# Two-layer block of S5, gated-linear and retention heads with state outputs

A Trainium2 kernel in raw Bass, and a series of changes to it. Each change is traced through the code, then its result is given.

For each of `DEPTH` layers the kernel normalises `x`, multiplies it by `NCH` projection chunks, runs S5, gated-linear and retention heads, and adds `KT` output chunks back into `x`. SP loads each weight chunk as two halves into a ring of four `wring` slots; Scalar copies a half to `w_hi`, Pool writes the remainder to `w_lo`, and the Tensor engine forms three products per tile in PSUM banks `pr`. Scalar or Vector evacuates each bank, and `ring_free` lets a bank be written again only after the use three places earlier has been read. Constants lie side by side in `cs` and arrive in parts, each with its own `cst_in` semaphore. All order between engines comes from counted semaphores; `step` attaches an increment to an instruction and `settle` waits for the engine's own last one.

## The inputs

The reference program's inputs, by name, type and shape:

~~~text
x_prompt: float32 [1, 256, 1024]
x_sample: float32 [8, 1, 1024]
state_s5_re: float32 [2, 8, 16, 64]
state_s5_im: float32 [2, 8, 16, 64]
state_hgrn: float32 [2, 8, 4, 64, 64]
state_gla: float32 [2, 8, 4, 32, 64]
state_ret: float32 [2, 8, 4, 32, 64]
norm_w: float32 [2, 1024]
final_norm_w: float32 [1024]
w_in: float32 [2, 1024, 3088]
w_out: float32 [2, 1024, 1024]
s5_lam_re: float32 [2, 16, 64]
s5_lam_im: float32 [2, 16, 64]
s5_log_step: float32 [2, 16]
s5_b_re: float32 [2, 16, 64, 16]
s5_b_im: float32 [2, 16, 64, 16]
s5_c_re: float32 [2, 16, 16, 64]
s5_c_im: float32 [2, 16, 16, 64]
s5_d: float32 [2, 256]
s5_w_glu: float32 [2, 256, 256]
hgrn_lb_logits: float32 [2, 256]
hgrn_norm_w: float32 [2, 256]
gla_w_gate_up: float32 [2, 16, 128]
gla_b_gate: float32 [2, 128]
gla_norm_w: float32 [2, 256]
ret_norm_w: float32 [2, 256]
~~~

## The kernel

This version passes the check below. Parts that the changes do not touch are left out, as marked.

~~~python
from contextlib import ExitStack
import numpy as np
import concourse.bass as bass
from concourse import mybir
F32 = mybir.dt.float32
I32 = mybir.dt.int32
F32R = mybir.dt.float32r
ALU = mybir.AluOpType
ACT = mybir.ActivationFunctionType
P = 128
DEPTH = 2
D = 1024
KT = D // P
TP = 256
NS = 8
TT = TP + NS
NCH = 25
NZ = 8
NP = NCH - NZ
BL = 32
NB = TP // BL
NL = 5
SL = 4
SC = TP // SL
S5T = 8
NPW = SL + 1
KH = KT // 2
RING = 4
WSLOTS = 4
A_LO_POOL = (0, 1, 2, 3)
A_LO_DVE = (4, 5, 6, 7)
EPS = 1e-6
LN2_HI, LN2_LO = 0.693359375, -2.12194440e-4
MAGIC = 12582912.0
TWO_PI = 6.283185
GELU_A, GELU_C = 0.044715, 0.7978845608028654
(C_F0, C_F1, C_LR, C_Q0, C_Q1, C_GQ, C_GK, C_I0, C_I1, C_GV0, C_GV1,
 C_RQ, C_RK, C_RV0, C_RV1, C_U0, C_U1) = range(NP)
CHUNKS = [768, 896, 2048, 512, 640, 1536, 1664, 1024, 1152, 1792, 1920, 2320, 2448, 2576, 2704, 0, 128,
          256, 384, 1280, 1408, 2064, 2192, 2832, 2960]
(Q_NORM, Q_FINAL, Q_LOGIT, Q_GLAB, Q_HEADG, Q_S5D, Q_LR, Q_LI, Q_LS, Q_END) = np.cumsum(
    [0, DEPTH * KT, KT, DEPTH * 2, DEPTH, DEPTH * 6, DEPTH * S5T, DEPTH * S5T, DEPTH * S5T,
     DEPTH * S5T]).tolist()
_CW = [("m64", 2), ("m32", 4), ("m32q", 4), ("m2", 2), ("gamma", 1), ("mult", NPW + SC),
       ("reset", 3 * TT), ("ident", P), ("rot", P),
       ("cos", TT), ("sin", TT), ("kdec", TP), ("decay", 4 * TP),
       ("pair", P), ("sel_a", P), ("sel_b", P), ("mean64", P), ("rev", P), ("eye64", 64)]
CST_PARTS = ("m64", "reset", "cos")
CW = {}
_at = 0
for _n, _w in _CW:
    CW[_n] = (_at, _at + _w)
    _at += _w
CN = _at
CST_AT = [CW[_n][0] for _n in CST_PARTS] + [CN]
def constants():
# ... lines 57 to 73 left out
    t["eye64"] = (p[:, None] % 64 == np.arange(64)[None, :]) * 64.0
    t["m64"] = (p[:, None] // 64 == np.arange(2)[None, :]) * 1.0
    t["m32"] = (p[:, None] // 32 == np.arange(4)[None, :]) * 1.0
    t["m32q"] = t["m32"] * 32 ** -0.5
# ... lines 78 to 81 left out
    t["mult"] = np.tile(np.concatenate([np.arange(NPW), np.arange(SC)])[None, :], (P, 1))
    pos = np.arange(TT)
    t["reset"] = np.tile(np.where(pos < TP, pos % BL != 0, 0)[None, :], (P, 3))
# ... lines 85 to 100 left out
def build(nc, xt, w_in, w_out, par_d, s5m, w_glu, w_up, s5_in, hg_in, gla_in, ret_in, cst, msk,
          y_out, s5p_out, hgp_out, glap_out, retp_out, s5s_out, hgs_out, glas_out, rets_out):
    with ExitStack() as ctx:
        def sb(name, *shape, dt=F32):
            return ctx.enter_context(nc.sbuf_tensor(name, [P, *shape], dt))
        def sem(name):
            return ctx.enter_context(nc.semaphore(name))
# ... lines 108 to 156 left out
        LS = DEPTH * S5T
# ... lines 158 to 184 left out
        NY = S5T * (NS + SC)
# ... lines 186 to 190 left out
        pr = [ctx.enter_context(nc.psum_tensor(f"pr{i}", [P, 512], F32)) for i in range(3)]
        wk = ctx.enter_context(nc.psum_tensor("wk", [P, 5, 512], F32))
        def c(name):
            return cs[:, CW[name][0]:CW[name][1]]
        x_in = [sem(f"x_in{i}") for i in range(2)]
        par_in, small_in = sem("par_in"), sem("small_in")
        cst_in = [sem(f"cst_in{i}") for i in range(3)]
        w_in_sem = [sem(f"w_slot{i}") for i in range(RING)]
        wup_in, angles_ready = sem("wup_in"), sem("angles_ready")
        wg_in = sem("wg_in")
        s5m_in = sem("s5m_in")
        state_out = sem("state_out")
        s5s_used, s5f_ready, r2_used = (sem(n) for n in ("s5s_used", "s5f_ready", "r2_used"))
        ss_in = sem("ss_in")
        out_sem = sem("out_sem")
        sum_ready, diag_used = sem("sum_ready"), sem("diag_used")
        whi_ready, wlo_ready, half_done = sem("whi_ready"), sem("wlo_ready"), sem("half_done")
        ahi_ready, alo_pool, alo_dve = sem("ahi_ready"), sem("alo_pool"), sem("alo_dve")
        ms_done, proj_done, lrup_done, s5v_done, diag_done, lvl_done, tr_done, kv_done = (
            sem(n) for n in ("ms_done", "proj_done", "lrup_done", "s5v_done", "diag_done", "lvl_done", "tr_done", "kv_done"))
        rot_done, rsc_done, y_done, vb_done, o_done, rst_done, so_done, glu_done = (
            sem(n) for n in ("rot_done", "rsc_done", "y_done", "vb_done", "o_done", "rst_done", "so_done", "glu_done"))
        mean_done, var_done, out_done, gtr_done, kt_done = (
            sem(n) for n in ("mean_done", "var_done", "out_done", "gtr_done", "kt_done"))
        act_step, sq_ready, rstd_ready, chunk_evac, l_ready, k3_ready, eb_ready, lexp_ready, tr_evac = (
            sem(n) for n in ("act_step", "sq_ready", "rstd_ready", "chunk_evac", "l_ready", "k3_ready", "eb_ready", "lexp_ready", "tr_evac"))
        gtr_evac, sin_ready, y_evac, tanh_ready, glu_tanh, osq_ready, ors_ready, lb_act, lb2_act = (
            sem(n) for n in ("gtr_evac", "sin_ready", "y_evac", "tanh_ready", "glu_tanh", "osq_ready", "ors_ready", "lb_act", "lb2_act"))
        dve_step, h_ready, t_ready, ls_ready, b_ready, de_ready, ld_ready, ql_ready, att_ready, lvl_used = (
            sem(n) for n in ("dve_step", "h_ready", "t_ready", "ls_ready", "b_ready", "de_ready", "ld_ready", "ql_ready", "att_ready", "lvl_used"))
        lb_ready, ph_ready, tab_ready, tmat_ready, u_ready, s5v_used, s_ready, ke_ready, qv_ready = (
            sem(n) for n in ("lb_ready", "ph_ready", "tab_ready", "tmat_ready", "u_ready", "s5v_used", "s_ready", "ke_ready", "qv_ready"))
        s3_ready, rqm_ready, attr_ready, kvb_ready, ss_ready, tin_ready, yg_ready, qm_ready, vb_used, ym_ready = (
            sem(n) for n in ("s3_ready", "rqm_ready", "attr_ready", "kvb_ready", "ss_ready", "tin_ready", "yg_ready", "qm_ready", "vb_used", "ym_ready"))
        o_ready, mean_used, mix_ready, out_used, fin_ready, st_ready, lm_ready, zero_ready = (
            sem(n) for n in ("o_ready", "mean_used", "mix_ready", "out_used", "fin_ready", "st_ready", "lm_ready", "zero_ready"))
        pool_step, bb_ready, ca_ready, fs_ready, vd_ready, q4_ready, s5s_part, set_ready = (
            sem(n) for n in ("pool_step", "bb_ready", "ca_ready", "fs_ready", "vd_ready", "q4_ready", "s5s_part", "set_ready"))
        def chain(eng, steps):
            last = [None, {}]
            def step(ins, signal=None):
                s = signal if signal is not None else steps
                n = last[1].get(s.name, 0) + 1
                last[1][s.name] = n
                ins.then_inc(s, 1)
                last[0] = (s, n)
            def settle():
                eng.wait_ge(*last[0])
            return step, settle
        def par(col, n=1):
            return parm[:, col:col + n]
        def qrt(ap, q):
            return ap[32 * q:32 * q + 32]
        USES = NCH + 2 + 6 + KT
        def ring_free(eng, layer, i):
            i -= 3
            if i < 0:
                layer, i = layer - 1, i + USES
            if layer < 0:
                return
            if i < NCH:
                eng.wait_ge(chunk_evac, layer * NCH + i + 1)
            elif i < NCH + 2:
                eng.wait_ge(mean_used, layer * 2 + i - NCH + 1)
            elif i < NCH + 8:
                t = i - NCH - 2
                eng.wait_ge(ors_ready, layer * 8 + t + (1 if t < 4 else 2))
            else:
                eng.wait_ge(out_used, layer * KT + i - NCH - 8 + 1)
        def half_used(eng, j):
            if j < 0:
                return
            before, i = divmod(j // 2, NCH + KT)
            if j % 2 == 0:
                eng.wait_ge(half_done, j // 2 + 1)
            elif i < NCH:
                eng.wait_ge(proj_done, before * NCH + i + 1)
            else:
                eng.wait_ge(out_done, before * KT + i - NCH + 1)
        def part_ready(eng, n, k):
            if k in A_LO_DVE:
                eng.wait_ge(alo_dve, n * len(A_LO_DVE) + A_LO_DVE.index(k) + 1)
            else:
                eng.wait_ge(alo_pool, n * len(A_LO_POOL) + A_LO_POOL.index(k) + 1)
        def ring_bank(layer, i):
            return pr[(layer * USES + i) % 3]
        block = ctx.enter_context(nc.Block())
        @block.sync
        def _(sp):
            def const(i):
                part = slice(CST_AT[i], CST_AT[i + 1])
                sp.dma_start(cs[:, part], cst[:, part]).then_inc(cst_in[i], 16)
            for i in range(2):
                half = slice(KT // 2 * i, KT // 2 * (i + 1))
                sp.dma_start(x[:, half, :], xt[:, half, :]).then_inc(x_in[i], 16)
            use = 0
            def chunk(src):
                nonlocal use
                for half in (slice(0, KH), slice(KH, KT)):
                    if use >= RING:
                        sp.wait_ge(wlo_ready, use - RING + 1)
                    sp.dma_start(wring[:, use % RING, :, :], src[:, half]).then_inc(w_in_sem[use % RING], 16)
                    use += 1
            for layer in range(DEPTH):
                for i in range(NCH):
                    chunk(w_in[layer, i])
                    if layer == 0 and i == 1:
                        sp.dma_start(wup[0:16, :, :], w_up).then_inc(wup_in, 16)
                        sp.dma_start(s5m_t[:, :, :, :], s5m[0]).then_inc(s5m_in, 16)
                    if layer == 0 and i == 2:
                        const(1)
                    if layer == 0 and i == 4:
                        sp.dma_start(s5i[:, :, :, :, :], s5_in).then_inc(small_in, 16)
                        sp.dma_start(masks[:, :, :], msk).then_inc(small_in, 16)
                        const(2)
                    if i == 8:
                        if layer:
                            sp.wait_ge(state_out, 16 * 8 * layer)
                            sp.wait_ge(so_done, layer)
                            sp.wait_ge(glu_done, layer)
                        sp.dma_start(wg[:, :, :, :], w_glu[layer]).then_inc(wg_in, 16)
                        sp.dma_start(ss[:, 0:2, :, :], hg_in[layer]).then_inc(ss_in, 16)
                        sp.dma_start(ss[:, 2, :, :], gla_in[layer]).then_inc(ss_in, 16)
                        sp.dma_start(ss[:, 3, :, :], ret_in[layer]).then_inc(ss_in, 16)
                for i in range(KT):
                    chunk(w_out[layer, i])
                    if i == 0 and layer + 1 < DEPTH:
                        sp.wait_ge(bb_ready, layer + 1)
                        sp.wait_ge(ca_ready, layer + 1)
                        sp.dma_start(s5m_t[:, :, :, :], s5m[layer + 1]).then_inc(s5m_in, 16)
                    if i == 4:
                        sp.wait_ge(s5f_ready, layer + 1)
                        sp.wait_ge(s3_ready, layer + 1)
                        sp.wait_ge(ss_ready, layer + 1)
                        sp.wait_ge(st_ready, layer + 1)
                    if i >= 4:
                        states = ((s5p_out[layer], s5f[:, :, :]), (s5s_out[layer], s5n[:, :, :, :]),
                                  (hgp_out[layer], s3[:, 0:2, NB, :]), (glap_out[layer], s3[:, 2, NB, :]),
                                  (retp_out[layer], retf[:, :]), (hgs_out[layer], ss[:, 0:2, :, :]),
                                  (glas_out[layer], ss[:, 2, :, :]), (rets_out[layer], ss[:, 3, :, :]))
                        for dst, src in states[2 * (i - 4):2 * (i - 4) + 2]:
                            sp.dma_start(dst, src).then_inc(state_out, 16)
            sp.wait_ge(state_out, 16 * 8 * DEPTH)
            for k in range(0, KT, 2):
                sp.wait_ge(fin_ready, k + 2)
                sp.dma_start(y_out[:, k:k + 2, :], h[:, k:k + 2, :]).then_inc(out_sem, 16)
            sp.wait_ge(out_sem, 16 * KT // 2)
        @block.tensor
        def _(pe):
            use = [0]
            def product(layer, i, done, operand):
                ring_free(pe, layer, i)
                for half in range(2):
                    slot = use[0] % WSLOTS
                    use[0] += 1
                    pe.wait_ge(wlo_ready, use[0])
                    for n in range(KH):
                        k = KH * half + n
                        if operand is not None:
                            part_ready(pe, operand, k)
                        for p, (w, a) in enumerate(((w_hi, a_hi), (w_hi, a_lo), (w_lo, a_hi))):
                            mm = nc.tensor.matmul(ring_bank(layer, i)[:, 0:TT], w[:, slot, n, :], a[:, k, :],
                                                  start=(k == 0 and p == 0), stop=(k == KT - 1 and p == 2))
                    mm.then_inc(done if half else half_done, 1)
            def mean_square(n):
                if n:
                    pe.wait_ge(sum_ready, n)
                    nc.tensor.matmul(wk[:, 0, 0:TT], ones_d[:, :], h[:, 0, :], start=True, stop=False)
                    pe.wait_ge(sq_ready, n * KT + KT)
                    nc.tensor.matmul(wk[:, 0, 0:TT], ones_d[:, :], h[:, KT - 1, :], start=False, stop=True).then_inc(ms_done, 1)
                    return
                for k in range(KT):
                    pe.wait_ge(sq_ready, k + 1)
                    mm = nc.tensor.matmul(wk[:, 0, 0:TT], ones_d[:, :], h[:, k, :], start=(k == 0), stop=(k == KT - 1))
                mm.then_inc(ms_done, 1)
            def project(layer, i):
                product(layer, i, proj_done, 2 * layer if i == 0 else None)
            def low_rank(layer):
                pe.wait_ge(chunk_evac, layer * NCH + C_LR + 1)
                if layer == 0:
                    pe.wait_ge(wup_in, 16)
                nc.tensor.matmul(wk[:, 1, 0:TT], wup[0:16, layer, :], lr_t[0:16, :], start=True, stop=True)\
                    .then_inc(lrup_done, 1)
            def s5_turn(layer):
# ... lines 375 to 390 left out
            def s5_inputs(layer):
                pe.wait_ge(u_ready, layer + 1)
                pe.wait_ge(gtr_evac, layer * 4 + 4)
                for n in range(2):
                    for s in range(S5T):
                        a = (NS + SC) * (s % 4)
                        mm = nc.tensor.matmul(wk[:, 2 * n + s // 4, a:a + NS + SC], gtr[:, n, s, :], ub[:, s, 0:NS + SC],
                                              start=True, stop=True)
                mm.then_inc(s5v_done, 1)
            def s5_outputs(layer, n):
# ... lines 401 to 406 left out
                for s in range(4 * n, 4 * n + 4):
                    dst = wk[:, 4, 72 * (s - 4 * n):72 * (s - 4 * n) + 72]
                    nc.tensor.matmul(dst, tmat[:, s, :], ub[:, s, NS:], start=True, stop=False)
                    nc.tensor.matmul(dst, ca_re[:, s, 1:NPW, :].rearrange("p j c -> p (j c)"), sr[:, s, :],
                                     start=False, stop=False)
                    mm = nc.tensor.matmul(dst, ca_im[:, s, 1:NPW, :].rearrange("p j c -> p (j c)"), si[:, s, :],
                                          start=False, stop=True)
                mm.then_inc(y_done, 1)
            def diagonal(layer):
                pe.wait_ge(qv_ready, layer + 1)
                pe.wait_ge(lvl_used, layer * NL + NL)
                if layer == 0:
                    pe.wait_ge(cst_in[2], 16)
                for t in range(2):
                    nc.tensor.matmul(wk[:, t, 0:TP], c("mean64"), qk[:, t, 0:TP], start=True, stop=True)
                    mm = nc.tensor.matmul(wk[:, t, TP:2 * TP], c("pair")[64 * t:64 * t + 64, :], qk[64 * t:64 * t + 64, 2, 0:TP], start=True, stop=True)
                mm.then_inc(diag_done, 1)
            def level(layer, n):
                pe.wait_ge(ql_ready, layer * NL + n + 1)
                if n >= 2:
                    pe.wait_ge(lvl_used, layer * NL + n - 1)
                bank = 2 * (n % 2)
                for blk in range(2):
                    S, T = slice(P * blk, P * blk + P), slice(64 * blk, 64 * blk + 64)
                    for t in range(2):
                        a = P * (2 * t + blk)
                        nc.tensor.matmul(wk[:, bank, a:a + P], dl[n % 3][:, t, S], ql[n % 2][:, 2 * t:2 * t + 2, T],
                                         start=True, stop=True)
                    mm = nc.tensor.matmul(wk[:, bank + 1, TP * blk:TP * blk + TP], dl[n % 3][:, 2, S], ql[n % 2][:, 4:8, T],
                                          start=True, stop=True)
                mm.then_inc(lvl_done, 1)
            def turn(layer, r, tiles):
                if r:
                    pe.wait_ge(tr_evac, layer * 6 + r)
                else:
                    if layer:
                        pe.wait_ge(o_ready, layer * 4)
                for n, t in enumerate(tiles):
                    mm = nc.tensor.transpose(wk[:, 4, P * n:P * n + P], t, c("ident"))
                mm.then_inc(tr_done, 1)
# ... lines 447 to 479 left out
            def sample_v(layer, n):
                pe.wait_ge(vd_ready, layer * 3 + n + 1)
                if n == 0:
                    pe.wait_ge(s5v_used, layer + 1)
                    for t in range(2):
                        mm = nc.tensor.matmul(wk[:, t, :], c("mean64"), vd[:, t, :], start=True, stop=True)
                else:
                    for t in range(2):
                        mm = nc.tensor.matmul(wk[:, 1 + n, :], c(("sel_a", "sel_b")[t]), vd[:, t, :],
                                              start=(t == 0), stop=(t == 1))
                mm.then_inc(vb_done, 1)
# ... lines 491 to 510 left out
            def ret_outputs(layer):
                for t in range(2):
                    for hh in range(2):
                        rows = slice(64 * hh, 64 * hh + 64)
                        nc.tensor.matmul(wk[rows, 2, TP * t:TP * t + TP], vt[:, 0, 4 + t, rows], attr[:, 2 * t + hh, 0:TP],
                                         start=(t == 0), stop=False, skip_group_check=True)
                        mm = nc.tensor.matmul(wk[rows, 2, TP * t + P:TP * t + TP], vt[:, 1, 4 + t, rows],
                                              attr[:, 2 * t + hh, TP:384], start=False, stop=(t == 1), skip_group_check=True)
                mm.then_inc(o_done, 1)
                for blk in range(2):
                    mm = nc.tensor.matmul(wk[:, 3, 0:TP], krt[:, blk, :],
                                          vt[:, blk, 4:6, :].rearrange("p a c -> p (a c)"), start=(blk == 0), stop=(blk == 1))
                mm.then_inc(rst_done, 1)
            def sample_outputs(layer):
                pe.wait_ge(ss_ready, layer + 1)
                pe.wait_ge(q4_ready, layer + 1)
                pe.wait_ge(y_evac, layer * 2 + 2)
                for t in range(2):
                    for b in range(NS):
                        a = 2 * (NS * t + b)
                        nc.tensor.matmul(wk[0:64, 4, a:a + 2], ss[:, t, b, :], qs_hg[:, t, b, :], start=True, stop=True)
                for n in range(2):
                    for b in range(NS):
                        a = 32 + 4 * (NS * n + b)
                        mm = nc.tensor.matmul(wk[0:64, 4, a:a + 4], ss[:, 2 + n, b, :], qs_gr[:, n, b, :], start=True, stop=True)
                mm.then_inc(so_done, 1)
            def glu_gate(layer):
                pe.wait_ge(yg_ready, layer + 1)
                pe.wait_ge(wg_in, 16 * (layer + 1))
                pe.wait_ge(o_ready, layer * 4 + 2)
                for m in range(2):
                    for k in range(2):
                        mm = nc.tensor.matmul(wk[:, m, 0:TT], wg[:, k, m, :], yg[:, k, :],
                                              start=(k == 0), stop=(k == 1))
                mm.then_inc(glu_done, 1)
            def ret_means(layer):
                pe.wait_ge(o_ready, layer * 4 + 4)
                for t in range(2):
                    i = NCH + t
                    ring_free(pe, layer, i)
                    nc.tensor.matmul(ring_bank(layer, i)[:, 0:TT], c("mean64"), o[:, 4 + t, :], start=True, stop=True)\
                        .then_inc(mean_done, 1)
            def head_norms(layer):
                for t in range(6):
                    i = NCH + 2 + t
                    ring_free(pe, layer, i)
                    pe.wait_ge(osq_ready, layer * 2 + (1 if t < 4 else 2))
                    nc.tensor.matmul(ring_bank(layer, i)[:, 0:TT], c("mean64"), osq[:, t, :], start=True, stop=True)\
                        .then_inc(var_done, 1)
            def project_out(layer, m):
                product(layer, NCH + 8 + m, out_done, 2 * layer + 1 if m == 0 else None)
            pe.wait_ge(zero_ready, 1)
            for layer in range(DEPTH):
                mean_square(layer)
                for i in range(NCH - 1):
                    project(layer, i)
                    if i == C_Q0:
                        low_rank(layer)
                    if C_I1 <= i < C_I1 + NL:
                        level(layer, i - C_I1)
                    if i == C_GV0:
                        pe.wait_ge(ke_ready, layer + 1)
                        turn(layer, 0, [ke[:, t, 0:P] for t in range(3)])
                    if i == C_GV1:
                        turn(layer, 1, [ke[:, t, P:TP] for t in range(3)])
                    if i == C_RQ:
                        turn(layer, 2, [v[:, t, P * b:P * b + P] for b in range(2) for t in range(2)])
                    if i == C_RK:
                        turn(layer, 3, [v[:, 2 + t, P * b:P * b + P] for b in range(2) for t in range(2)])
# ... lines 580 to 604 left out
                gated_outputs(layer, 0)
                s5_outputs(layer, 1)
                gated_outputs(layer, 1)
                ret_outputs(layer)
                sample_outputs(layer)
                project(layer, NCH - 1)
                ret_means(layer)
                glu_gate(layer)
                head_norms(layer)
                for m in range(KT):
                    project_out(layer, m)
            mean_square(DEPTH)
        @block.scalar
        def _(act):
            step, settle = chain(act, act_step)
            fn = nc.scalar.activation
            def use_logs():
                nc.scalar.preload_act_table_set("natural_log_exp_and_others")
            def use_silu():
                nc.scalar.preload_act_table_set("silu_and_others")
            def rsqrt_of(src, dst, signal):
                step(fn(dst, src, ACT.Ln, bias=EPS))
                settle()
                step(fn(dst, dst, ACT.Exp, scale=-0.5), signal)
            def norm(n):
                for k in range(KT):
                    if n == 0 and k % (KT // 2) == 0:
                        act.wait_ge(x_in[2 * k // KT], 16)
                    if n:
                        act.wait_ge(out_used, (n - 1) * KT + k + 1)
                    step(fn(h[:, k, :], x[:, k, :], ACT.Square), sq_ready)
                    if n and k < KT - 1:
                        split_weights((n - 1) * (NCH + KT) + NCH + k + 2)
                act.wait_ge(ms_done, n + 1)
                if n:
                    act.wait_ge(h_ready, n * KT)
                rsqrt_of(wk[:, 0, 0:TT], rstd, rstd_ready)
                if n:
                    split_weights(n * (NCH + KT) + 1)
            def split_weights(chunk):
                if chunk >= DEPTH * (NCH + KT):
                    return
                for j in (2 * chunk, 2 * chunk + 1):
                    act.wait_ge(w_in_sem[j % RING], 16 * (j // RING + 1))
                    half_used(act, j - WSLOTS)
                    step(fn(w_hi[:, j % WSLOTS, :, :], wring[:, j % RING, :, :], ACT.Copy), whi_ready)
            def split_operand(n, tiles=range(KT)):
                for k in tiles:
                    if n % 2 == 0:
                        act.wait_ge(h_ready, n // 2 * KT + k + 1)
                        if n and k == 0:
                            act.wait_ge(out_done, n // 2 * KT)
                    else:
                        act.wait_ge(mix_ready, n // 2 * KT + k + 1)
                        if k == 0:
                            act.wait_ge(proj_done, (n // 2 + 1) * NCH)
                    step(fn(a_hi[:, k, :], zs[:, k, :], ACT.Copy), ahi_ready)
            def evac(layer, i, dst):
                act.wait_ge(proj_done, layer * NCH + i + 1)
                m = dst.shape[0]
                step(fn(dst, ring_bank(layer, i)[0:m, 0:TT], ACT.Copy), chunk_evac)
                split_weights(layer * (NCH + KT) + i + 2)
            def sines(s, c):
                step(fn(s[:, :, :], s[:, :, :], ACT.Sin, scale=TWO_PI))
                step(fn(c[:, :, :], c[:, :, :], ACT.Sin, scale=TWO_PI), sin_ready)
            def evac_heads(layer, i, t, heads, masks):
                act.wait_ge(proj_done, layer * NCH + i + 1)
                for n in range(heads.shape[1]):
                    step(fn(heads[:, n, :], ring_bank(layer, i)[:, 0:TT], ACT.Copy, scale=c(masks)[:, n:n + 1]))
                step(fn(q3[:, t, :], ring_bank(layer, i)[:, 0:TT], ACT.Copy, scale=64.0 if t < 2 else 32 ** -0.5), chunk_evac)
                split_weights(layer * (NCH + KT) + i + 2)
            def lower_bounds():
                act.wait_ge(lb_ready, 1)
                step(fn(lbt[:, :, 1], lbt[:, :, 0], ACT.Abs))
                settle()
                step(fn(lbt[:, :, 1], lbt[:, :, 1], ACT.Exp, scale=-1.0))
                settle()
                step(fn(lbt[:, :, 1], lbt[:, :, 1], ACT.Ln, bias=1.0), lb_act)
# ... lines 683 to 711 left out
            def level_exp(layer, n):
                act.wait_ge(ld_ready, layer * NL + n + 1)
                step(fn(dl[n % 3], dl[n % 3], ACT.Exp), lexp_ready)
# ... lines 715 to 720 left out
            def s5_turned(layer, rounds):
                for r in rounds:
                    act.wait_ge(gtr_done, layer * 4 + r + 1)
                    step(fn(gtr[:, r // 2, 4 * (r % 2):4 * (r % 2) + 4, :].rearrange("p s m -> p (s m)"),
                            wk[:, r, :], ACT.Copy), gtr_evac)
            def silu(layer, i):
                act.wait_ge(proj_done, layer * NCH + i + 1)
                step(fn(zs[:, i - NP, :], ring_bank(layer, i)[:, 0:TT], ACT.Silu), chunk_evac)
                split_weights(layer * (NCH + KT) + i + 2)
            def s5_evac(layer, n):
                act.wait_ge(y_done, layer * 2 + n + 1)
                step(fn(yb[:, NY // 2 * n:NY // 2 * n + NY // 2], wk[:, 4, 0:NY // 2], ACT.Copy), y_evac)
            act.dma_start(parm[:, :], par_d).then_inc(par_in, 16)
            act.dma_start(cs[:, 0:CST_AT[1]], cst[:, 0:CST_AT[1]]).then_inc(cst_in[0], 16)
            use_logs()
            for layer in range(DEPTH):
                if layer == 0:
                    split_weights(0)
                norm(layer)
                split_operand(2 * layer)
                if layer == 0:
                    split_weights(1)
                if layer == 0:
                    act.wait_ge(par_in, 16)
                    act.wait_ge(cst_in[0], 16)
                    lower_bounds()
                    use_silu()
# ... lines 748 to 752 left out
                evac(layer, C_LR, lr_t[0:16, :])
                evac_heads(layer, C_Q0, 0, qv[:, 0:2, :], "m64")
                gate_logs(layer)
                evac_heads(layer, C_Q1, 1, qv[:, 2:4, :], "m64")
# ... lines 757 to 806 left out
        def _(dve):
# ... lines 808 to 810 left out
            def scale_x(n, weights, signal):
                dve.wait_ge(rstd_ready, n + 1)
                for k in range(KT):
                    step(stt(out=h[:, k, :], in0=x[:, k, :], scalar=par(weights + k), in1=rstd,
                             op0=ALU.mult, op1=ALU.mult), signal)
                if n < DEPTH:
                    lower_parts(2 * n)
# ... lines 818 to 821 left out
            def lower_bounds():
                step(tt(lbt[:, :, 0], par(Q_LOGIT + 2, 2), par(Q_LOGIT, 2), ALU.subtract), lb_ready)
                step(nc.vector.memset(lbc[:, 0, :, :], 0.0))
                dve.wait_ge(lb_act, 1)
                step(ts(lbt[:, :, 2], lbt[:, :, 0], 0.0, None, ALU.min))
                step(ts(lbt[:, :, 3], lbt[:, :, 0], 0.0, None, ALU.max))
                settle()
                step(tt(lbc[:, 1, :, 0], lbt[:, :, 2], lbt[:, :, 1], ALU.subtract))
                step(stt(out=lbc[:, 1, :, 1], in0=lbt[:, :, 3], scalar=-1.0, in1=lbt[:, :, 1], op0=ALU.mult, op1=ALU.subtract))
                settle()
                step(tt(lbc[:, 1, :, 2], lbc[:, 1, :, 1], lbc[:, 1, :, 0], ALU.subtract))
                settle()
# ... lines 834 to 927 left out
            def s5_c(layer):
                L = slice(S5T * layer, S5T * layer + S5T)
# ... lines 930 to 946 left out
            def s5_b(layer):
                L = slice(S5T * layer, S5T * layer + S5T)
# ... lines 949 to 1029 left out
            def gate(layer):
# ... lines 1031 to 1047 left out
                step(tt(ke[:, :, 0:TP].rearrange("p a (b t) -> p a b t", t=BL),
                        bb[:, :, :, BL - 1:BL].to_broadcast([P, 3, NB, BL]), bb, ALU.subtract), de_ready)
            def halves(ap, n):
                return ap.rearrange("p g (n w h) -> p g n w h", w=2, h=1 << n)
            def level_diff(layer, n):
                if n >= 3:
                    dve.wait_ge(lvl_done, layer * NL + n - 2)
                b = halves(tl[:, :, 0:TP], n)
                d = halves(dl[n % 3], n)
                hh = 1 << n
                mid = b[:, :, :, 0, hh - 1:hh].to_broadcast([P, 3, TP // (2 * hh), hh])
                step(tt(d[:, :, :, 1, :], b[:, :, :, 1, :], mid, ALU.subtract))
                step(tt(d[:, :, :, 0, :], mid, b[:, :, :, 0, :], ALU.subtract), ld_ready)
# ... lines 1061 to 1072 left out
            def level_scores(layer, n):
                dve.wait_ge(lvl_done, layer * NL + n + 1)
                settle()
                for g in range(2):
                    out = halves(att[:, g], n)[:, :, :, 1, :]
                    data = wk[:, 2 * (n % 2) + g, :].rearrange("p (g n h) -> p g n h", g=8, h=1 << n)
                    mk = masks[:, n, :].rearrange("p (n h) -> p n h", h=1 << n).unsqueeze(1).to_broadcast([P, 8, 64 >> n, 1 << n])
                    step(nc.vector.copy_predicated(out, mk, data), lvl_used if g else None)
# ... lines 1081 to 1092 left out
            def carry(layer):
# ... lines 1094 to 1098 left out
                for b in range(NB):
                    kv = wk[:, b % 4, 192 * (b // 4):192 * (b // 4) + 192].rearrange("p (a c) -> p a c", a=3)
                    if b:
                        settle()
                        for t in range(3):
                            step(stt(out=s3[:, t, b + 1, :], in0=s3[:, t, b, :], scalar=dec[:, t, b, BL - 1:BL],
                                     in1=kv[:, t, :], op0=ALU.mult, op1=ALU.add), s3_ready if b == NB - 1 and t == 2 else None)
                    else:
                        step(cp(s3[:, :, 1, :], kv))
            def rotary(layer):
                dve.wait_ge(rot_done, layer + 1)
                step(tt(rt1, r2[:, :, :], c("cos").unsqueeze(1).to_broadcast([P, 2, TT]), ALU.mult))
                step(tt(rt2, wk[:, 2:4, 0:TT], c("sin").unsqueeze(1).to_broadcast([P, 2, TT]), ALU.mult), r2_used)
                settle()
                step(tt(r2[:, :, :], rt1, rt2, ALU.add))
                settle()
                for n in range(2):
                    step(ts(rqm[:, n, :], r2[:, 0, :], c("m2")[:, n:n + 1], None, ALU.mult))
                step(tt(kd[:, :], r2[:, 1, 0:TP], c("kdec"), ALU.mult), rqm_ready)
            def ret_decay(layer):
                dve.wait_ge(rsc_done, layer + 1)
                dec = c("decay").rearrange("p (a t) -> p a t", a=4)
                step(tt(attr[:, :, 0:TP], wk[:, 0:4, 0:TP], dec, ALU.mult))
                step(tt(attr[:, :, TP:384], wk[:, 0:4, TP:384], dec[:, :, 0:P], ALU.mult), attr_ready)
# ... lines 1123 to 1181 left out
            def center(layer):
                for t in range(2):
                    dve.wait_ge(mean_done, layer * 2 + t + 1)
                    step(tt(o[:, 4 + t, :], o[:, 4 + t, :], ring_bank(layer, NCH + t)[:, 0:TT], ALU.subtract), mean_used)
            def square_outputs(layer, part):
                settle()
                step(tt(osq[:, part, :], o[:, part, :], o[:, part, :], ALU.mult), osq_ready)
            def head_gates(layer, tiles):
                dve.wait_ge(chunk_evac, layer * NCH + NP + 2 + tiles.stop)
                settle()
                for t in tiles:
                    step(stt(out=zs[:, 2 + t, :], in0=o[:, t, :], scalar=par(Q_HEADG + layer * 6 + t), in1=zs[:, 2 + t, :],
                             op0=ALU.mult, op1=ALU.mult))
            def head_mix(layer):
                for t in range(6):
                    if t in (0, 4):
                        dve.wait_ge(ors_ready, layer * 8 + (5 if t == 0 else 8))
                        settle()
                    step(tt(zs[:, 2 + t, :], zs[:, 2 + t, :], rs[:, t, :], ALU.mult), mix_ready)
                lower_parts(2 * layer + 1)
            def residual(layer, m):
                dve.wait_ge(out_done, layer * KT + m + 1)
                step(tt(x[:, m, :], x[:, m, :], ring_bank(layer, NCH + 8 + m)[:, 0:TT], ALU.add), out_used)
            def sum_squares(layer, m):
                dve.wait_ge(sq_ready, (layer + 1) * KT + m + 1)
                settle()
                step(tt(h[:, 0, :], h[:, 0, :], h[:, m, :], ALU.add), sum_ready if m == KT - 2 else None)
            step(nc.vector.memset(ones_d[:, :], 1.0 / D), zero_ready)
            step(nc.vector.memset(sr[:, :, 0:1], 0.0))
            step(nc.vector.memset(si[:, :, 0:1], 0.0))
            settle()
            dve.wait_ge(par_in, 16)
            dve.wait_ge(cst_in[0], 16)
            s5_phases()
            for layer in range(DEPTH):
# ... lines 1217 to 1222 left out
                if layer == 0:
                    dve.wait_ge(cst_in[1], 16)
                gate(layer)
                level_diff(layer, 0)
# ... lines 1227 to 1233 left out
                step(tt(ke[:, :, 0:TP], ke[:, :, 0:TP], k3[:, :, 0:TP], ALU.mult), ke_ready)
                level_operands(layer, 1)
                settle()
                level_diff(layer, 2)
                if layer == 0:
                    dve.wait_ge(small_in, 32)
                    dve.wait_ge(cst_in[2], 16)
                for n in range(NL):
                    level_scores(layer, n)
                    if n + 2 < NL:
                        level_operands(layer, n + 2)
                        settle()
                    if n < 2:
# ... lines 1247 to 1263 left out
                center(layer)
                square_outputs(layer, slice(4, 6))
                s5_mix(layer)
                head_gates(layer, range(4, 6))
                head_mix(layer)
                for m in range(KT):
                    if m > 1:
                        sum_squares(layer, m - 1)
                    residual(layer, m)
            scale_x(DEPTH, Q_FINAL, fin_ready)
        @block.gpsimd
        def _(pool):
            step, settle = chain(pool, pool_step)
            tt, cp = nc.gpsimd.tensor_tensor, nc.gpsimd.tensor_copy
            def s5_samples(layer):
                L = slice(S5T * layer, S5T * layer + S5T)
# ... lines 1280 to 1282 left out
                if layer == 0:
                    pool.wait_ge(small_in, 32)
                step(tt(s5t[:, 0, :, :], s_r, a_r, ALU.mult))
                step(tt(s5t[:, 1, :, :], s_i, a_i, ALU.mult))
# ... lines 1287 to 1292 left out
                step(tt(s5t[:, 2, :, :], s5t[:, 2, :, :], s5t[:, 3, :, :], ALU.add), s5s_part)
            def split_weights(last):
                for j in range(split[0], 2 * min(last + 1, DEPTH * (NCH + KT))):
                    pool.wait_ge(whi_ready, j + 1)
                    half_used(pool, j - WSLOTS)
                    step(tt(w_lo[:, j % WSLOTS, :, :], wring[:, j % RING, :, :],
                            w_hi[:, j % WSLOTS, :, :].bitcast(F32), ALU.subtract), wlo_ready)
                    split[0] = j + 1
            def lower_parts(n):
                for k in A_LO_POOL:
                    pool.wait_ge(ahi_ready, n * KT + k + 1)
                    step(tt(a_lo[:, k, :], zs[:, k, :], a_hi[:, k, :].bitcast(F32), ALU.subtract), alo_pool)
            def sample_v(layer, n):
                pool.wait_ge(chunk_evac, layer * NCH + (C_I1, C_GV1, C_RV1)[n] + 1)
                if n == 0:
                    pool.wait_ge(lvl_done, layer * NL + NL)
                    pool.wait_ge(bb_ready, layer + 1)
                else:
                    pool.wait_ge(vb_done, layer * 3 + n)
                for t in range(2):
                    step(tt(vd[:, t, :].rearrange("p (b c) -> p b c", b=NS),
                            v[:, 2 * n + t, TP:TT].unsqueeze(2).to_broadcast([P, NS, 64]),
                            c("eye64").unsqueeze(1).to_broadcast([P, NS, 64]), ALU.mult), vd_ready if t else None)
            def sample_gates(layer):
                pool.wait_ge(eb_ready, layer * 2 + 1)
                pool.wait_ge(rqm_ready, layer + 1)
                pool.wait_ge(ss_in, 48 * (layer + 1))
                step(cp(f4[:, 0:3, :], eb[:, :, TP:TT]))
                step(cp(f4[:, 3, :], c("gamma").to_broadcast([P, NS])))
# ... lines 1322 to 1336 left out
            for layer in range(DEPTH):
# ... lines 1338 to 1342 left out
                if layer == 0:
                    for n in range(2):
                        pool.wait_ge(cst_in[n], 16)
                s5_samples(layer)
                split_weights(at + 15)
# ... lines 1348 to 1359 left out
_OUTS = [("y", (P, KT, TT)), ("s5p", (DEPTH, P, 2, S5T)), ("hgp", (DEPTH, P, 2, 64)), ("glap", (DEPTH, P, 64)),
         ("retp", (DEPTH, P, 64)), ("s5s", (DEPTH, P, 2, S5T, NS)), ("hgs", (DEPTH, P, 2, NS, 64)),
         ("glas", (DEPTH, P, NS, 64)), ("rets", (DEPTH, P, NS, 64))]
def layouts(d):
    f = {k: np.ascontiguousarray(a) for k, a in d.items()}
    L = DEPTH
# ... lines 1366 to 1375 left out
    def tiles(a, n):
        return a.reshape(-1, P).T
    def s5(a):
        return a.reshape(L * S5T, P).T
    heads = np.stack([f["hgrn_norm_w"].reshape(L, 2, P), f["gla_norm_w"].reshape(L, 2, P),
                      f["ret_norm_w"].reshape(L, 2, P)], 1)
    skip = np.tile(f["s5_d"].reshape(L, S5T, 1, 32), (1, 1, 4, 1))
# ... lines 1383 to 1402 left out
def kernel(**inputs):
# ... lines 1404 to 1407 left out
    args = [nc.dram_tensor(k, a.shape, mybir.dt.from_np(a.dtype), kind="ExternalInput").ap() for k, a in arrays.items()]
    args += [nc.dram_tensor("out_" + k, shape, F32, kind="ExternalOutput").ap() for k, shape in _OUTS]
# ... lines 1410 to 1412 left out
    L = DEPTH
# ... lines 1414 to 1425 left out
~~~

## The check

Each version is built for the chip and then run in the instruction-level simulator with its race detector on. The run must end, and the outputs must be finite and agree with the reference within bounds. A version can fail by a data race (a PSUM bank conflict among them), a semaphore race, a deadlock, NaN or inf, wrong values, a read of memory that it has not written, or a refusal by the build. The simulator fills memory that was never written with NaN and refuses most reads of bytes that still belong to an earlier tile.

## Change 1, to the kernel above

This one passes the check and is taken as given; some later changes start from it.

~~~diff
--- before.py
+++ after.py
@@ -27,8 +27,8 @@
 KH = KT // 2
 RING = 4
 WSLOTS = 4
-A_LO_POOL = (0, 1, 2, 3)
-A_LO_DVE = (4, 5, 6, 7)
+A_LO_POOL = (0, 1, 2, 4)
+A_LO_DVE = (3, 5, 6, 7)
 EPS = 1e-6
 LN2_HI, LN2_LO = 0.693359375, -2.12194440e-4
 MAGIC = 12582912.0
@@ -1267,9 +1267,11 @@
                 head_gates(layer, range(4, 6))
                 head_mix(layer)
                 for m in range(KT):
-                    if m > 1:
+                    if m == KT - 1:
                         sum_squares(layer, m - 1)
                     residual(layer, m)
+                    if 1 < m < KT - 1:
+                        sum_squares(layer, m - 1)
             scale_x(DEPTH, Q_FINAL, fin_ready)
         @block.gpsimd
         def _(pool):
~~~

## Change 2, on top of change 1

This one passes the check and is taken as given; a later change starts from it.

~~~diff
--- before.py
+++ after.py
@@ -45,7 +45,7 @@
        ("reset", 3 * TT), ("ident", P), ("rot", P),
        ("cos", TT), ("sin", TT), ("kdec", TP), ("decay", 4 * TP),
        ("pair", P), ("sel_a", P), ("sel_b", P), ("mean64", P), ("rev", P), ("eye64", 64)]
-CST_PARTS = ("m64", "reset", "cos")
+CST_PARTS = ("m64", "reset", "cos", "decay")
 CW = {}
 _at = 0
 for _n, _w in _CW:
@@ -194,7 +194,7 @@
             return cs[:, CW[name][0]:CW[name][1]]
         x_in = [sem(f"x_in{i}") for i in range(2)]
         par_in, small_in = sem("par_in"), sem("small_in")
-        cst_in = [sem(f"cst_in{i}") for i in range(3)]
+        cst_in = [sem(f"cst_in{i}") for i in range(4)]
         w_in_sem = [sem(f"w_slot{i}") for i in range(RING)]
         wup_in, angles_ready = sem("wup_in"), sem("angles_ready")
         wg_in = sem("wg_in")
@@ -297,13 +297,14 @@
                     if layer == 0 and i == 1:
                         sp.dma_start(wup[0:16, :, :], w_up).then_inc(wup_in, 16)
                         sp.dma_start(s5m_t[:, :, :, :], s5m[0]).then_inc(s5m_in, 16)
-                    if layer == 0 and i == 2:
+                    if layer == 0 and i == 3:
                         const(1)
-                    if layer == 0 and i == 4:
+                    if layer == 0 and i == 5:
                         sp.dma_start(s5i[:, :, :, :, :], s5_in).then_inc(small_in, 16)
                         sp.dma_start(masks[:, :, :], msk).then_inc(small_in, 16)
-                        const(2)
-                    if i == 8:
+                    if layer == 0 and i in (7, 9):
+                        const(2 if i == 7 else 3)
+                    if i == 11:
                         if layer:
                             sp.wait_ge(state_out, 16 * 8 * layer)
                             sp.wait_ge(so_done, layer)
@@ -416,7 +417,7 @@
                 pe.wait_ge(qv_ready, layer + 1)
                 pe.wait_ge(lvl_used, layer * NL + NL)
                 if layer == 0:
-                    pe.wait_ge(cst_in[2], 16)
+                    pe.wait_ge(cst_in[3], 16)
                 for t in range(2):
                     nc.tensor.matmul(wk[:, t, 0:TP], c("mean64"), qk[:, t, 0:TP], start=True, stop=True)
                     mm = nc.tensor.matmul(wk[:, t, TP:2 * TP], c("pair")[64 * t:64 * t + 64, :], qk[64 * t:64 * t + 64, 2, 0:TP], start=True, stop=True)
@@ -641,10 +642,10 @@
                 rsqrt_of(wk[:, 0, 0:TT], rstd, rstd_ready)
                 if n:
                     split_weights(n * (NCH + KT) + 1)
-            def split_weights(chunk):
+            def split_weights(chunk, halves=range(2)):
                 if chunk >= DEPTH * (NCH + KT):
                     return
-                for j in (2 * chunk, 2 * chunk + 1):
+                for j in (2 * chunk + n for n in halves):
                     act.wait_ge(w_in_sem[j % RING], 16 * (j // RING + 1))
                     half_used(act, j - WSLOTS)
                     step(fn(w_hi[:, j % WSLOTS, :, :], wring[:, j % RING, :, :], ACT.Copy), whi_ready)
@@ -660,19 +661,21 @@
                             act.wait_ge(proj_done, (n // 2 + 1) * NCH)
                     step(fn(a_hi[:, k, :], zs[:, k, :], ACT.Copy), ahi_ready)
             def evac(layer, i, dst):
+                split_weights(layer * (NCH + KT) + i + 2, [0])
                 act.wait_ge(proj_done, layer * NCH + i + 1)
                 m = dst.shape[0]
                 step(fn(dst, ring_bank(layer, i)[0:m, 0:TT], ACT.Copy), chunk_evac)
-                split_weights(layer * (NCH + KT) + i + 2)
+                split_weights(layer * (NCH + KT) + i + 2, [1])
             def sines(s, c):
                 step(fn(s[:, :, :], s[:, :, :], ACT.Sin, scale=TWO_PI))
                 step(fn(c[:, :, :], c[:, :, :], ACT.Sin, scale=TWO_PI), sin_ready)
             def evac_heads(layer, i, t, heads, masks):
+                split_weights(layer * (NCH + KT) + i + 2, [0])
                 act.wait_ge(proj_done, layer * NCH + i + 1)
                 for n in range(heads.shape[1]):
                     step(fn(heads[:, n, :], ring_bank(layer, i)[:, 0:TT], ACT.Copy, scale=c(masks)[:, n:n + 1]))
                 step(fn(q3[:, t, :], ring_bank(layer, i)[:, 0:TT], ACT.Copy, scale=64.0 if t < 2 else 32 ** -0.5), chunk_evac)
-                split_weights(layer * (NCH + KT) + i + 2)
+                split_weights(layer * (NCH + KT) + i + 2, [1])
             def lower_bounds():
                 act.wait_ge(lb_ready, 1)
                 step(fn(lbt[:, :, 1], lbt[:, :, 0], ACT.Abs))
@@ -724,9 +727,10 @@
                     step(fn(gtr[:, r // 2, 4 * (r % 2):4 * (r % 2) + 4, :].rearrange("p s m -> p (s m)"),
                             wk[:, r, :], ACT.Copy), gtr_evac)
             def silu(layer, i):
+                split_weights(layer * (NCH + KT) + i + 2, [0])
                 act.wait_ge(proj_done, layer * NCH + i + 1)
                 step(fn(zs[:, i - NP, :], ring_bank(layer, i)[:, 0:TT], ACT.Silu), chunk_evac)
-                split_weights(layer * (NCH + KT) + i + 2)
+                split_weights(layer * (NCH + KT) + i + 2, [1])
             def s5_evac(layer, n):
                 act.wait_ge(y_done, layer * 2 + n + 1)
                 step(fn(yb[:, NY // 2 * n:NY // 2 * n + NY // 2], wk[:, 4, 0:NY // 2], ACT.Copy), y_evac)
@@ -1107,6 +1111,9 @@
                         step(cp(s3[:, :, 1, :], kv))
             def rotary(layer):
                 dve.wait_ge(rot_done, layer + 1)
+                if layer == 0:
+                    dve.wait_ge(cst_in[2], 16)
+                    dve.wait_ge(cst_in[3], 16)
                 step(tt(rt1, r2[:, :, :], c("cos").unsqueeze(1).to_broadcast([P, 2, TT]), ALU.mult))
                 step(tt(rt2, wk[:, 2:4, 0:TT], c("sin").unsqueeze(1).to_broadcast([P, 2, TT]), ALU.mult), r2_used)
                 settle()
@@ -1237,7 +1244,6 @@
                 level_diff(layer, 2)
                 if layer == 0:
                     dve.wait_ge(small_in, 32)
-                    dve.wait_ge(cst_in[2], 16)
                 for n in range(NL):
                     level_scores(layer, n)
                     if n + 2 < NL:
@@ -1306,6 +1312,8 @@
                     step(tt(a_lo[:, k, :], zs[:, k, :], a_hi[:, k, :].bitcast(F32), ALU.subtract), alo_pool)
             def sample_v(layer, n):
                 pool.wait_ge(chunk_evac, layer * NCH + (C_I1, C_GV1, C_RV1)[n] + 1)
+                if n == 0 and layer == 0:
+                    pool.wait_ge(cst_in[3], 16)
                 if n == 0:
                     pool.wait_ge(lvl_done, layer * NL + NL)
                     pool.wait_ge(bb_ready, layer + 1)
~~~

## Change 3, on top of change 2

~~~diff
--- before.py
+++ after.py
@@ -571,6 +571,8 @@
                         level(layer, i - C_I1)
                     if i == C_GV0:
                         pe.wait_ge(ke_ready, layer + 1)
+                        if layer == 0:
+                            pe.wait_ge(cst_in[1], 16)
                         turn(layer, 0, [ke[:, t, 0:P] for t in range(3)])
                     if i == C_GV1:
                         turn(layer, 1, [ke[:, t, P:TP] for t in range(3)])
@@ -632,10 +634,10 @@
                     if n == 0 and k % (KT // 2) == 0:
                         act.wait_ge(x_in[2 * k // KT], 16)
                     if n:
+                        if k < KT - 1:
+                            split_weights((n - 1) * (NCH + KT) + NCH + k + 2)
                         act.wait_ge(out_used, (n - 1) * KT + k + 1)
                     step(fn(h[:, k, :], x[:, k, :], ACT.Square), sq_ready)
-                    if n and k < KT - 1:
-                        split_weights((n - 1) * (NCH + KT) + NCH + k + 2)
                 act.wait_ge(ms_done, n + 1)
                 if n:
                     act.wait_ge(h_ready, n * KT)
@@ -1273,11 +1275,9 @@
                 head_gates(layer, range(4, 6))
                 head_mix(layer)
                 for m in range(KT):
-                    if m == KT - 1:
+                    if m > 1:
                         sum_squares(layer, m - 1)
                     residual(layer, m)
-                    if 1 < m < KT - 1:
-                        sum_squares(layer, m - 1)
             scale_x(DEPTH, Q_FINAL, fin_ready)
         @block.gpsimd
         def _(pool):
@@ -1312,8 +1312,6 @@
                     step(tt(a_lo[:, k, :], zs[:, k, :], a_hi[:, k, :].bitcast(F32), ALU.subtract), alo_pool)
             def sample_v(layer, n):
                 pool.wait_ge(chunk_evac, layer * NCH + (C_I1, C_GV1, C_RV1)[n] + 1)
-                if n == 0 and layer == 0:
-                    pool.wait_ge(cst_in[3], 16)
                 if n == 0:
                     pool.wait_ge(lvl_done, layer * NL + NL)
                     pool.wait_ge(bb_ready, layer + 1)
~~~

The change adds a `cst_in[1]` wait before the first `turn`, drops the Pool wait on `cst_in[3]`, splits weights before the `out_used` wait in `norm`, and puts `sum_squares` before `residual` again. Two things are to be checked: whether `split_weights` in `norm` waits on nothing that needs the following Square, and whether the remaining waits in Pool's `sample_v` order its `eye64` read after that load.

In `norm`, the moved call splits chunk `NCH + k + 2`, so its `half_used` waits need `half_done` and `out_done` of output tile k. Square k already needs `out_used` of tile k, which `residual` raises only after that `out_done`. The chunk's loads wait for `w_lo` of the halves four back; those are tile k's halves, which `project_out` has consumed. Square k raises only `sq_ready`, for `sum_squares` and `mean_square`. Through `sum_squares` it holds back `residual` of tiles after k, which tile k's product does not need, so the split waits on nothing behind it. Tile 6 is still the last added and raises `sum_ready`.

`eye64` is in part 3, issued after chunk 9, ahead of halves 20 onwards. Pool waits for `lvl_done` at 5; that level follows `project` of chunk 12, which waits for `wlo_ready` at 26, so half 25 had its full `w_in_sem` count. Both copies span 128 partitions, hence 16 engines. The Trainium skill's page "DMA: Bandwidth & Descriptors" says an engine's increment lands only after all its earlier writes. `eye64` has therefore landed before Pool reads it. Part 1 is issued after chunk 3, so the new `cst_in[1]` wait is met.

Verdict: it passes the check.

Result: the version passed the check.

## Change 4, on top of change 1

~~~diff
--- before.py
+++ after.py
@@ -45,7 +45,7 @@
        ("reset", 3 * TT), ("ident", P), ("rot", P),
        ("cos", TT), ("sin", TT), ("kdec", TP), ("decay", 4 * TP),
        ("pair", P), ("sel_a", P), ("sel_b", P), ("mean64", P), ("rev", P), ("eye64", 64)]
-CST_PARTS = ("m64", "reset", "cos")
+CST_PARTS = ("m64", "reset", "cos", "decay")
 CW = {}
 _at = 0
 for _n, _w in _CW:
~~~

The change adds "decay" to `CST_PARTS`, so `CST_AT` gains a boundary at that column, and leaves the `const` calls and `cst_in` as they were. Two things are to be checked: whether the `const` calls together with the Scalar queue's load still fill every column of `cs` that is read, and whether each wait on `cst_in[2]` still covers the columns read after it.

`CST_AT` now holds 0, 82, 1130, 1914 and 3642. The Scalar queue loads columns 0 to 82. `const(1)` loads 82 to 1130, with `reset`, `ident` and `rot`. `const(2)` loads 1130 to 1914, with `cos`, `sin` and `kdec`. The version it starts from let the last slice run on to `CN`. The 1728 columns from 1914 on are now part 3, and SP calls `const` only with 1 and 2. `decay`, `pair`, `sel_a`, `sel_b`, `mean64`, `rev` and `eye64` are never loaded.

`cst_in[2]` still reaches 16, so every wait on it passes. `diagonal` waits on it and then gives `c("mean64")` and `c("pair")` to its matmuls, and both lie above column 1914. Pool's `sample_v` multiplies by `c("eye64")` and `ret_decay` takes `c("decay")` from the same range. The wait vouches for a part that these reads do not touch, so they reach bytes of `cs` that no load has written. The products need these constants, so the fault is more than a simulator rule.

Verdict: it reads memory that it has not written, or goes out of bounds.

Result: the version read memory that it had not written, or went out of bounds.

~~~text
RuntimeError: Attempt to read data for sbuf tensor cs (id: 14) accessed memory that's uninitialized
~~~

## Change 5, on top of change 1

~~~diff
--- before.py
+++ after.py
@@ -641,10 +641,10 @@
                 rsqrt_of(wk[:, 0, 0:TT], rstd, rstd_ready)
                 if n:
                     split_weights(n * (NCH + KT) + 1)
-            def split_weights(chunk):
+            def split_weights(chunk, halves=range(2)):
                 if chunk >= DEPTH * (NCH + KT):
                     return
-                for j in (2 * chunk, 2 * chunk + 1):
+                for j in (2 * chunk + n for n in halves):
                     act.wait_ge(w_in_sem[j % RING], 16 * (j // RING + 1))
                     half_used(act, j - WSLOTS)
                     step(fn(w_hi[:, j % WSLOTS, :, :], wring[:, j % RING, :, :], ACT.Copy), whi_ready)
@@ -660,6 +660,7 @@
                             act.wait_ge(proj_done, (n // 2 + 1) * NCH)
                     step(fn(a_hi[:, k, :], zs[:, k, :], ACT.Copy), ahi_ready)
             def evac(layer, i, dst):
+                split_weights(layer * (NCH + KT) + i + 2, [0])
                 act.wait_ge(proj_done, layer * NCH + i + 1)
                 m = dst.shape[0]
                 step(fn(dst, ring_bank(layer, i)[0:m, 0:TT], ACT.Copy), chunk_evac)
~~~

The change gives `split_weights` a `halves` argument and makes `evac` call it for the first half before waiting on `proj_done`, keeping the later call. Two things are to be checked: whether the first-half call's `half_used` wait can be met before `evac` raises `chunk_evac`, and whether each weight half is split exactly once, so that `whi_ready` reaches `j + 1` only when half `j` is in `w_hi`.

In layer 0 the first half of chunk i + 2 is j = 2 * (i + 2), and `half_used(act, j - WSLOTS)` asks for `half_done` at i + 1. The Tensor engine raises that after the first half of chunk i, which needs `chunk_evac` only from chunks before i and `wlo_ready` at 2 * i + 1. The early call does not need the `chunk_evac` that its own `evac` raises later.

The later call passes no `halves`, so `range(2)` takes both halves, the first for a second time. In `evac(layer, C_LR, lr_t[0:16, :])`, half 8 is copied into slot 0 of `w_hi` before the `proj_done` wait and once more after it. The second copy's `half_done` at 3 vouches for half 4, the slot's previous content; `proj_done` at 3 covers halves 4 and 5. No wait holds it until the first write of half 8 has finished, so two writes of `w_hi` race, in every `evac`.

Each repeat also adds one to `whi_ready`, so Pool's `j + 1` wait can pass for a half not yet split. That fault needs the repeated write's increment, so the race comes first.

Verdict: it fails with a data race.

Result: the version failed with a data race.

~~~text
RaceCondition: Single-core race (core 0)
WRITE(w_hi) without proper synchronization with prior op WRITE(w_hi) which is Activation instruction #30, but this WRITE is only synchronized with Activation instructions through #26.
Prior Instruction I-3071 : ACT Activation wait:S[half_done]>=1 out=[dt.float32r@w_hi_set:[[2048, 128], [1, 512]]] in=[dt.float32@wring_set:[[2048, 128], [1, 512]], 0, 1, 0] func=ActivationFunctionType.Copy  update:S[whi_ready]++1
Current Instruction I-3076 : ACT Activation wait:S[half_done]>=1 out=[dt.float32r@w_hi_set:[[2048, 128], [1, 512]]] in=[dt.float32@wring_set:[[2048, 128], [1, 512]], 0, 1, 0] func=ActivationFunctionType.Copy  update:S[whi_ready]++1
~~~
